# A change to a kernel

A Trainium2 kernel in raw Bass. Each change is traced through the code before it is run; then its result is given, and at the end why.

## The inputs

From the reference program:

~~~python
D_MODEL = 1024
BATCH = 1
SEQ = 512
DEPTH = 1
DEC_BATCH = 8
DEC_SEQ = 1
PAST_LEN = 2048
PAGE_SIZE = 128
HEAD_DIM = D_MODEL // 16
NSA_HEADS = 8
NSA_KV_HEADS = 2
NSA_GROUP = NSA_HEADS // NSA_KV_HEADS
MLSTM_HEADS = 4
POOL_GROUPS = 4
NSA_W = NSA_HEADS * HEAD_DIM
KV_W = NSA_KV_HEADS * HEAD_DIM
MLSTM_W = MLSTM_HEADS * HEAD_DIM
POOL_W = POOL_GROUPS * HEAD_DIM
MIX_W = NSA_W + MLSTM_W + POOL_W
IN_SPLITS = (NSA_W, 6 * KV_W, 3 * NSA_HEADS, 3 * MLSTM_W, 2 * MLSTM_HEADS, MLSTM_W, POOL_W)
IN_W = NSA_W + 6 * KV_W + 3 * NSA_HEADS + 3 * MLSTM_W + 2 * MLSTM_HEADS + MLSTM_W + POOL_W
CMP_STRIDE = 16
CMP_LEN = 2 * CMP_STRIDE
SLC_BLOCK = 64
SLC_RATIO = SLC_BLOCK // CMP_STRIDE
N_SEL = 16
WINDOW = 512
Q_BLOCK = 128
MLSTM_CHUNK = 64
POOL_WINDOWS = (2, 4, 8, 16)
POOL_STATE = 15
D_FF = 2816
FFN_CONV = 3
RMS_EPS = 1e-6
NEG = -1e30
FORCE = 1e6
kernel_name = 'hybrid_nsa_mlstm_pool_decoder_step'
~~~

The reference program's inputs, by name, type and shape:

~~~text
x_prompt: float32 [1, 512, 1024]
x_sample: float32 [8, 1, 1024]
cache_k: float32 [1, 160, 128, 2, 2, 64]
cache_v: float32 [1, 160, 128, 2, 2, 64]
cache_win_k: float32 [1, 8, 512, 2, 64]
cache_win_v: float32 [1, 8, 512, 2, 64]
state_mlstm_C: float32 [1, 8, 4, 64, 64]
state_mlstm_n: float32 [1, 8, 4, 64]
state_mlstm_m: float32 [1, 8, 4]
state_pool: float32 [1, 8, 15, 256]
state_ffn_conv: float32 [1, 8, 2, 5632]
page_table: int32 [8, 16]
c_prompt: float32 [1, 1024]
c_sample: float32 [8, 1024]
norm1_g: float32 [1, 1024]
norm2_g: float32 [1, 1024]
ada_w: float32 [1, 1024, 6144]
ada_b: float32 [1, 6144]
w_in: float32 [1, 1024, 2592]
nsa_cmp_pos: float32 [1, 2, 32, 64]
nsa_cmp_w: float32 [1, 2, 64, 64]
nsa_cmp_b: float32 [1, 2, 64]
mlstm_gate_b: float32 [1, 8]
pool_w: float32 [1, 4, 64, 64]
pool_scale: float32 [1, 256]
w_out: float32 [1, 1024, 1024]
ffn_w_up: float32 [1, 1024, 5632]
ffn_conv_w: float32 [1, 3, 5632]
ffn_conv_b: float32 [1, 5632]
ffn_w_down: float32 [1, 2816, 1024]
final_g: float32 [1024]
~~~

## The kernel

This version passes the check below. Parts that the changes do not touch are left out, as marked.

~~~python
from contextlib import ExitStack
import numpy as np
import concourse.bass as bass
from concourse import mybir
F32 = mybir.dt.float32
F32R = mybir.dt.float32r
I32 = mybir.dt.int32
ALU = mybir.AluOpType
ACT = mybir.ActivationFunctionType
AX = mybir.AxisListType.X
P = 128
D = 1024
KD = D // P
S = 512
NB = 8
T = S + NB
ST = S // P
HD = 64
G = 4
NH = 8
PAGE = 128
NPG = 16
NPHYS = 160
HALF = NPG // 2
NCB = 127
NCP = S // 16 - 1
NSB = 33
NSEL = 16
NCAND = NSB - 3
FF = 2816
FC = FF // P
SCALE = HD ** -0.5
NEG = -1e30
EPS = 1e-6
(T_Q, T_KC, T_VC, T_KS, T_KW, T_MK, T_MQ, T_MO, T_PU, T_G, T_VS, T_VW, T_MV) = (0, 4, 5, 6, 7, 8, 10, 12, 14, 16, 17, 18, 19)
N_IN = 21
# ... lines 37 to 39 left out
TH = T // 2
EARLY = 16
EARLY_GROUP = [i // 4 for i in range(EARLY)]
EXTRA = 3
RAW = 3
# ... lines 45 to 68 left out
PART1, PART2 = plan()
N_A = 16 + N_IN
# ... lines 71 to 75 left out
NSLOT = CHUNK0[-1] // KD
# ... lines 77 to 99 left out
PLACE = places()
BEFORE = [max((o for o in range(g) if PLACE[o] == PLACE[g]), default=None) for g in range(NSLOT)]
# ... lines 102 to 125 left out
def trunk_kernel(nc, xT, wst, par_d, con_d, hot_d, ltri_d, pt_d, cacheA, cacheV, winK, winV, mC, mst, plst, ffst,
                 o_y, o_fm, o_vn, o_st, o_snv, o_wk, o_wv, o_C, o_m, o_pool, o_sC, o_sn, o_sm, o_spool, o_ffp, o_ffs):
    with ExitStack() as ctx:
        def sb(name, shape, dt=F32):
            return ctx.enter_context(nc.sbuf_tensor(name, shape, dt))
        def sem(name):
            return ctx.enter_context(nc.semaphore(name))
# ... lines 133 to 136 left out
        mix = arena[:, 0:4160].rearrange("p (k n) -> p k n", k=KD)
# ... lines 138 to 140 left out
        pT = big[:, 0:17 * T].rearrange("p (t n) -> p t n", t=17)
# ... lines 142 to 151 left out
        vn = sb("vn", [P, ST, 2 * P])
# ... lines 153 to 166 left out
        sall = sall_all[0:64, :]
        scm = sb("scm", [64, P])
# ... lines 169 to 181 left out
        sn, gN, _, smr, cst = lay(27464, [1152, 96, 260, 214, 1024])
        gN = gN.rearrange("p (i n) -> p i n", i=ST)
        tmpv = cst
        KEEP = 4160
        kN, wj, dt_, wk, hN, _, stS = lay(KEEP, [1024, 1024, 1024, 512, 1024, 3 * D, 520])
# ... lines 187 to 190 left out
        bc = [dt_[:, 0], dt_[:, 1], hN[:, 0:S].rearrange("p (i n) -> p i n", i=ST), hN[:, S:2 * S].rearrange("p (i n) -> p i n", i=ST)]
        hN = hN.rearrange("p (i n) -> p i n", i=ST)
# ... lines 193 to 200 left out
        grow, mro, _, md, pc, psum4, t16, res, mds, ee, arg, dec, fin, own, wsel = lay_x(
            0, [S, S, HOT, 2 * S, 2 * (S + 16), 4 * 32, 32, 260, 16, 16, 24, 6, 12, 4, 32])
        every, shm = arena[0:8, 28712:28712 + 152], smr[:, 0:HD]
        cs, pick = pc[:, S + 16:2 * S + 32], arena[0:8, 2192:2192 + 71]
        ctmp, tmp, pc = xf[:, 0:D], pc[:, 0:S], pc[:, 0:32 * 32]
        md = md.rearrange("p (t n) -> p t n", t=2)
        mds = mds.rearrange("p (t n) -> p t n", t=2)
# ... lines 208 to 221 left out
        pc = pc.rearrange("p (u n) -> p u n", n=32)
        swin, ptS = lay(12480 + 17 * T + NB * S, [520, (NPG + ST + 3) * 64])
        rank, simp, sel, ltri = lay(0, [NCAND * NCAND, 136, 4 * 32, 1024])
        sel = sel[0:64, :].rearrange("p (a n) -> p a n", a=4)
# ... lines 226 to 244 left out
        mx = sb("mx", [P, 4, 32])
# ... lines 246 to 257 left out
        bmax = arena[0:64, 28904:28944]
        strips = [slice(32 * j, 32 * j + 32) for j in range(4)]
        sg = sb("sg", [64, 4])
        ssx = sb("ssx", [64, 16])
        ps = ctx.enter_context(nc.psum_tensor("ps", [P, 8, 512], F32))
        def con_(name, a=0, b=None, rows=P):
            at, n = CON[name]
            return con[0:rows, at + a:at + (n if b is None else b)]
        def par_(name, a=0, b=None, lo=0, hi=P):
            at, n = PAR[name]
            return par[lo:hi, at + a:at + (n if b is None else b)]
        ident = con_("ident")
# ... lines 270 to 275 left out
        slot_done = sem("slot_done")
# ... lines 277 to 279 left out
        side_landed, ltri_landed = sem("side_landed"), sem("ltri_landed")
# ... lines 281 to 287 left out
        rec_landed = sem("rec_landed")
        ffst_landed = sem("ffst_landed")
        memset_done = sem("memset_done")
        early_out, state_out, end_out = sem("early_out"), sem("state_out"), sem("end_out")
# ... lines 292 to 300 left out
        comp_done, pooled_ready = sem("comp_done"), sem("pooled_ready")
        blocks_done, blocks_evac = sem("blocks_done"), sem("blocks_evac")
        cmp_scored, cmp_evac, sst_moved = sem("cmp_scored"), sem("cmp_evac"), [sem(f"sst_moved{i}") for i in range(2)]
        cwT_done, cwT_evac, wq_done, qw_ready, scm_ready = (sem("cwT_done"), sem("cwT_evac"), sem("wq_done"), sem("qw_ready"),
                                                            sem("scm_ready"))
        kn_T, sn_T, g_T, kn_evac, sn_evac, g_exp = (sem("kn_T"), sem("sn_T"), sem("g_T"), sem("kn_evac"),
                                                    sem("sn_evac"), sem("g_exp"))
        az_ready, ln_ready, rows_ready, r_T, rt_evac = (sem("az_ready"), sem("ln_ready"), sem("rows_ready"), sem("r_T"),
# ... lines 309 to 311 left out
        spread = nc.dram_tensor("gate_rows", (4, S), F32).ap()
        bc_landed, mscore_done, dmask_done, dt_done, w_done = ([sem(f"bc_landed{i}") for i in range(2)], sem("mscore_done"), sem("dmask_done"),
                                                             sem("dt_done"), sem("w_done"))
        num_done, num_evac, hT_done, mmix_ready = sem("num_done"), sem("num_evac"), sem("hT_done"), sem("mmix_ready")
        saz_ready, sln_ready, sexp_in, sexp_ready, srec_ready = (
            sem("saz_ready"), sem("sln_ready"), sem("sexp_in"), sem("sexp_ready"), sem("srec_ready"))
        shm_ready, shT_done = sem("shm_ready"), sem("shT_done")
        csc_done, pcx_ready, pcx_exp, pc_ready = sem("csc_done"), sem("pcx_ready"), sem("pcx_exp"), sem("pc_ready")
        qk_done, mx_ready, p_exp, p_ready, t_done = sem("qk_done"), sem("mx_ready"), sem("p_exp"), sem("p_ready"), sem("t_done")
        pt_act, pt_dve, pv_done, o_evac = sem("pt_act"), sem("pt_dve"), sem("pv_done"), sem("o_evac")
# ... lines 322 to 330 stand in the diff
        y_ready, silu_in, silu_out, x_ready, out_ready = (sem("y_ready"), sem("silu_in"), sem("silu_out"), sem("x_ready"),
                                                          sem("out_ready"))
        dve_step = sem("dve_step")
        def item_ready(eng, n):
            c = CHUNK0[n + 1]
            if c % KD == 0:
                eng.wait_ge(slot_done, c // KD)
            else:
                eng.wait_ge(item_done, sum(CHUNK0[i + 1] % KD != 0 for i in range(n + 1)))
        def raw_slot(g):
            kind, i = PLACE[g]
            return raw[:, i] if kind == "raw" else {"early": early, "extra": extra, "late": late}[kind][i].rearrange("p (k n) -> p k n", k=KD)
# ... lines 343 to 346 left out
        def landed(g):
            kind, i = PLACE[g]
            if kind in ("early", "late"):
                return early_landed[EARLY_GROUP[i]]
            return {"raw": raw_landed, "extra": extra_landed}[kind][i]
# ... lines 352 to 357 left out
        def windows_moved(eng):
            eng.wait_ge(wsc_evac, 3)
# ... lines 360 to 364 left out
        def _(sp):
            def load_slot(g):
                old = BEFORE[g]
                if old in SPLIT:
                    sp.wait_ge(lo_ready, SPLIT.index(old) + 1)
                elif old is not None:
                    sp.wait_ge(slot_done, old + 1)
                sp.dma_start(raw_slot(g), wst[g, :, :].rearrange("p (k n) -> p k n", k=KD)).then_inc(landed(g), 16)
# ... lines 373 to 391 left out
            for g in [*range(4), 16, 17, *range(4, 12), 18, *range(12, 16), *range(19, N_A + RAW)]:
                if g == 19:
# ... lines 394 to 396 left out
                    sp.wait_ge(slot_done, 8)
                    load_half(0)
                    half = 1
                load_slot(g)
                if g == 24:
                    sp.wait_ge(rest_landed, 48)
                    sp.dma_start(vc[NCB:P, :, :], par_("bv", hi=1).unsqueeze(1).broadcast_to([1, NB, P])).then_inc(side_landed, 16)
# ... lines 404 to 425 stand in the diff
                        sp.dma_start(vpages[b % 4 // 2][:, b % 2, half * HALF + j, :],
# ... lines 427 to 438 stand in the diff
            sp.wait_ge(pool_ready, 1)
            sp.dma_start(o_spool, zs[:, :, :, 1:16]).then_inc(state_out, 16)
            sp.wait_ge(mmix_ready, 1)
# ... lines 442 to 450 stand in the diff
            for b in range(2, NB):
                sp.wait_ge(spv_done, b - 1)
                load_window(b)
                if b + 2 < NB:
                    load_values(b + 2)
                if b == 5:
                    sp.wait_ge(srec_ready, 1)
                    sp.dma_start(o_sC, cst[:, :]).then_inc(state_out, 16)
                    sp.dma_start(o_sn, smr[0:32, 146:210]).then_inc(state_out, 16)
# ... lines 460 to 463 left out
            g0 = len(PART1) + RAW
            for g in range(g0, g0 + 6):
                load_slot(g)
                if g == g0 + 3:
                    sp.wait_ge(early_out, 16 * 5)
# ... lines 469 to 525 left out
        def _(pe):
# ... lines 527 to 656 left out
            pe.wait_ge(blocks_evac, NB)
# ... lines 658 to 663 left out
            pe.wait_ge(rows_ready, 1)
# ... lines 665 to 673 left out
            pe.wait_ge(pooled_ready, NB + 1)
            mm(ps[:, 6, 0:NCP], par_("cw", 0, P), pooled[:, 0, 0:NCP], start=True, stop=True)
            for j in range(4):
                mm(ps[strips[j], 6, P:2 * P], pooled[:, 1, 0:32], par_("cw", P, 2 * P), start=True, stop=False)
# ... lines 678 to 709 stand in the diff
                pe.wait_ge(rt_evac, 1)
                pe.wait_ge(blocks_evac, NB + 1)
                for c in range(4 * ST):
                    r, i = c // ST, c % ST
                    at = (c % 8) * 2 * NCP
                    last = mm(ps[:, r // 2, at:at + 2 * NCP], pT[:, r, i * P:(i + 1) * P], kct[:, 64:64 + 2 * NCP],
                              start=True, stop=True)
                last.then_inc(csc_done, 1)
            def window_scores(q):
                if q == 0:
                    pe.wait_ge(win_landed, 32)
                    pe.wait_ge(imp_moved, 1)
                else:
                    pe.wait_ge(wsc_evac, q)
                for j in range(4):
                    last = mm(ps[strips[j], 7, :], qs[:, 4 * q:4 * q + 4, :], kwin[:, 4 * q + j, :], start=True, stop=True)
                last.then_inc(wsc_done, 1)
            def chunk_scores(hh):
                r, t = hr[hh % 2], hh // 2
                if hh >= 2:
                    pe.wait_ge(w_done, hh - 1)
                else:
                    pe.wait_ge(kn_evac, 1)
                for c in range(ST):
                    col = slice(c * P, (c + 1) * P)
                    last = mm(ps[:, 4 + hh % 2, col], pT[r, T_MK + t, col], pT[r, T_MQ + t, col], start=True, stop=True)
                last.then_inc(mscore_done, 1)
            NUM = (6, 0)
            def inside(hh):
# ... lines 739 to 744 stand in the diff
                for c in range(ST):
                    mm(ps[:, NUM[hh % 2], c * 65:c * 65 + 65], wj[:, hh % 2, c, :], vm[:, c, hh, :], start=True, stop=True)
                for c in range(ST):
                    last = mm(ps[hr[hh % 2], 1, c * 65:c * 65 + 65], wk[:, hh % 2, c, :], vm[:, c, hh, :], start=True, stop=True)
                last.then_inc(u_done, 1)
# ... lines 750 to 756 left out
            def window_rows():
                pe.wait_ge(wsc_evac, 2)
                for q in range(2):
                    last = mm(ps[32 * q:32 * q + 32, 7, :], wsel[:, :], sst[:, q * S:(q + 1) * S], start=True, stop=True)
                last.then_inc(wsc_done, 1)
            def triple(g):
                if g:
                    pe.wait_ge(ada_copied, g)
                for i in range(3):
                    n = N_A + 3 * g + i
                    raw_wait(pe, n)
                    for k in range(KD):
                        last = mm(ps[strips[k % 4], 2, i * P:(i + 1) * P], sc[:, k, :], raw_slot(n)[:, k, :], start=(k < 4), stop=(k >= 4))
                    last.then_inc(slot_done, 1)
            def triple_turn(g):
                pe.wait_ge(ada_copied, g + 1)
                if g == 0:
                    pe.wait_ge(g_exp, 1)
                for i in range(3):
# ... lines 776 to 826 stand in the diff
                for c in range(NPG):
                    nc.tensor.transpose(ps[:, 4 + c // 8, (c % 8) * 64:(c % 8 + 1) * 64], sall[:, c * P:(c + 1) * P],
                                        ident[0:64, 0:64])
                for c in range(ST):
                    nc.tensor.transpose(ps[:, 6, c * 64:(c + 1) * 64], swin[0:64, c * P:(c + 1) * P], ident[0:64, 0:64])
                nc.tensor.transpose(ps[:, 7, 0:64], scm[:, :], ident[0:64, 0:64])
                nc.tensor.transpose(ps[0:NB, 7, 64:128], sall[:, NPG * P:NPG * P + NB], ident[0:64, 0:64])
                nc.tensor.transpose(ps[0:NB, 7, 128:192], swin[0:64, S:S + NB], ident[0:64, 0:64]).then_inc(spT_done, 1)
            def scores(u):
                hq, i, r = UNITS[u]
                n, t = (i + 1) * P, (T_KS, T_KW)[r]
                if u >= 2:
                    pe.wait_ge(p_exp, u - 1)
# ... lines 840 to 846 stand in the diff
                last.then_inc(qk_done, 1)
            def flip(u):
                hq, i, r = UNITS[u]
                pe.wait_ge(p_ready, u + 1)
                pe.wait_ge(p_pool, u + 1)
                if u == 0:
                    pe.wait_ge(pc_ready, 1)
# ... lines 854 to 937 left out
        def _(act):
            A = nc.scalar.activation
            chain = [0]
            def link(ins):
                chain[0] += 1
                ins.then_inc(act_step, 1)
                act.wait_ge(act_step, chain[0])
# ... lines 945 to 1000 left out
            def step(ev):
                if ev[0] == "lin":
# ... lines 1003 to 1008 left out
                    scale = SCALE if T_MK <= t < T_MK + 2 else 1.0
                    two = ps[:, 2 * (n % 2):2 * (n % 2) + 2, 0:TH]
# ... lines 1011 to 1047 left out
                elif ev[0] == "slc":
# ... lines 1049 to 1051 left out
                    if b >= 2 and s == 0:
                        act.wait_ge(sst_moved[b % 2], 64 * (b // 2))
                    at = b % 2 * S + s * 256
                    A(sst[:, at:at + 256], ps[:, 6, s * 256:s * 256 + 256], ACT.Identity).then_inc(slc_evac, 1)
                    if s:
                        if b >= 2:
                            act.wait_ge(cmp_scored, b - 1)
                        A(scs[:, b % 2, :], ps[:, 4, b % 2 * P:b % 2 * P + P], ACT.Identity).then_inc(cmp_evac, 1)
                        act.wait_ge(slc_evac, 2 * b + 2)
                        for j in range(4):
                            r = 32 * j + b % 4 * 8
                            act.dma_start(sall[8 * b:8 * b + 8, 0:2048].rearrange("p (s j n) -> p s j n", s=2, j=4)[:, :, j, :],
                                          sst[r:r + 8, b % 2 * S:b % 2 * S + S].rearrange("p (s n) -> p s n", s=2)).then_inc(sst_moved[b % 2], 16)
                elif ev[0] == "blocks":
                    act.wait_ge(blocks_done, ev[1] + 1)
                    A(vc[0:NCB, ev[1], :], ps[0:NCB, 5, 0:P], ACT.Identity).then_inc(blocks_evac, 1)
                elif ev == ("cmp", NB - 1):
                    act.wait_ge(cmp_scored, NB)
                    A(scm[:, 0:NCB], ps[0:64, 7, 0:NCB], ACT.Identity, bias=ssx[:, 14:15]).then_inc(scm_ready, 1)
                elif ev == ("rows",):
                    act.wait_ge(az_ready, 1)
                    link(A(lfo[0:4, :], lfo[0:4, :], ACT.Exp, scale=-1.0))
# ... lines 1074 to 1079 stand in the diff
            last.then_inc(kn_evac, 1)
            act.wait_ge(sn_T, 1)
# ... lines 1082 to 1089 stand in the diff
            act.wait_ge(blocks_done, NB + 1)
            for g in range(2):
                A(kct[hr[g], 64 + g * NCP:64 + (g + 1) * NCP], ps[hr[g], 6, 0:NCP], ACT.Identity, bias=par_("bk", lo=hr[g].start, hi=hr[g].stop))
            A(vcp[:, :], ps[:, 6, P:2 * P], ACT.Identity).then_inc(blocks_evac, 1)
            act.wait_ge(g_T, 1)
            A(gN[:, :, :], ps[:, 3, :].rearrange("p (i n) -> p i n", i=ST)[:, :, 64:88], ACT.Exp, scale=-1.0).then_inc(g_exp, 1)
            act.wait_ge(rt_evac, 1)
            def weights(hh):
                act.wait_ge(dmask_done, hh + 1)
                for c in range(ST):
                    last = A(dt_[:, hh % 2, c, :], dt_[:, hh % 2, c, :], ACT.Exp, bias=rT[:, c, 0, hh:hh + 1])
                last.then_inc(dt_done, 1)
            def window_read(q):
                act.wait_ge(wsc_done, q + 1)
                if q == 0:
# ... lines 1105 to 1112 stand in the diff
                    A(dec[hr[a], t, :], arg[hr[a], t, 0, a, :], ACT.Exp)
                A(fin[:, t, :, :], arg[:, t, 1, :, :], ACT.Exp).then_inc(inter_ready, 1)
            def triple_read(g):
                act.wait_ge(slot_done, N_A + 3 * g + 3)
# ... lines 1117 to 1150 stand in the diff
                if k >= 3:
                    v = k - 3
                    n = (UNITS[v][1] + 1) * P
                    act.wait_ge(t_done, v + 1)
                    if v >= 2:
                        act.wait_ge(pv_done, v - 1)
                    A(prT[:, v % 2, :, 0:n], ps[:, 4:6, 0:n], ACT.Identity).then_inc(pt_act, 1)
                if k < NU:
                    n = (UNITS[k][1] + 1) * P
                    act.wait_ge(mx_ready, k + 1)
                    for g in range(2):
                        last = A(pr[k % 3][:, g, 0:n], ps[:, 2 * (k % 2) + g, 0:n], ACT.Exp,
                                 bias=nmx[:, k % 2, g:g + 1], accum_out=sm[:, k % 2, g:g + 1])
                    last.then_inc(p_exp, 1)
                if k == 7:
                    act.wait_ge(saz_ready, 1)
                    link(A(mv[:, 4:5], mv[:, 4:5], ACT.Exp, scale=-1.0))
                    A(mv[:, 4:5], mv[:, 4:5], ACT.Ln, bias=1.0).then_inc(sln_ready, 1)
# ... lines 1169 to 1184 left out
            for m, (kind, t, _) in enumerate(PART2):
# ... lines 1186 to 1207 left out
                elif kind == "up":
# ... lines 1209 to 1223 left out
                    A(yab[:, b, :], zb[:, b, 2:T + 2], ACT.Identity, bias=par_("conv_b", t, t + 1),
                      scale=par_("conv_w", 3 * t + 2, 3 * t + 3)).then_inc(y_ready, 1)
# ... lines 1226 to 1244 left out
        def _(dve):
            V = nc.vector
            chain = [0]
            def link(ins):
                chain[0] += 1
                ins.then_inc(dve_step, 1)
                dve.wait_ge(dve_step, chain[0])
# ... lines 1252 to 1358 left out
            def group_mod(c):
# ... lines 1360 to 1366 left out
                two = slice(2 * c, 2 * c + 2)
                link(V.scalar_tensor_tensor(ab[:, two, :], mod[:, 8 + 2 * c:10 + 2 * c, :], 1.0,
                                            par_("g1", 2 * c, 2 * c + 2).unsqueeze(2).broadcast_to([P, 2, 9]), ALU.add, ALU.mult))
            def group_normed(c):
                two = slice(2 * c, 2 * c + 2)
# ... lines 1372 to 1402 left out
            for b in range(NB):
# ... lines 1404 to 1407 left out
                V.tensor_tensor(pooled[:, b % 2, 0:NCB], poolA.rearrange("p k n -> p (k n)")[:, 0:NCB],
                                poolB.rearrange("p k n -> p (k n)")[:, 1:NCB + 1], ALU.add).then_inc(pooled_ready, 1)
                dve.wait_ge(pooled_ready, b + 1)
# ... lines 1411 to 1416 left out
                elif b == 4:
                    gate_sums()
                elif b == 5:
# ... lines 1420 to 1425 stand in the diff
            V.tensor_tensor(pooled[:, :, 0:NCP], psum4[:, :, 0, 0:NCP], psum4[:, :, 1, 1:NCP + 1], ALU.add).then_inc(pooled_ready, 1)
            def masked_rows(hh):
                dve.wait_ge(bc_landed[hh // 2], 32)
                V.tensor_copy(ee[:, hh, :], bc[hh][:, :, P - 1]).then_inc(bc_evac, 1)
                dve.wait_ge(bc_evac, hh + 1)
                V.tensor_tensor(dt_[:, hh % 2, :, :], bc[hh], con_("ct").unsqueeze(1).broadcast_to([P, ST, P]), ALU.add).then_inc(dmask_done, 1)
            def exponents(t):
                dve.wait_ge(bc_evac, 2 * t + 2)
                dve.wait_ge(rt_evac, 1)
                two = slice(2 * t, 2 * t + 2)
# ... lines 1436 to 1438 left out
            def weighted(hh):
                dve.wait_ge(dt_done, hh + 1)
                dve.wait_ge(mscore_done, hh + 1)
                dve.wait_ge(kn_evac, 1)
                if hh >= 2:
                    dve.wait_ge(u_done, hh - 1)
                V.tensor_tensor(wj[:, hh % 2, :, :], ps[:, 4 + hh % 2, :].rearrange("p (i n) -> p i n", i=ST), dt_[:, hh % 2, :, :], ALU.mult)
                V.tensor_tensor(wk[:, hh % 2, :, :], kN[:, hh // 2, :, hr[hh % 2]],
                                dt_[:, hh % 2, :, P - 1].unsqueeze(2).broadcast_to([P, ST, HD]), ALU.mult).then_inc(w_done, 1)
                dve.wait_ge(w_done, hh + 1)
            def states(t):
                dve.wait_ge(u_done, 2 * t + 2)
                dve.wait_ge(inter_ready, t + 1)
                link(V.tensor_copy(stS[:, t, 0, :], ps[:, 1, 0:65]))
                for c in range(1, ST):
                    last = V.scalar_tensor_tensor(stS[:, t, c, :], stS[:, t, c - 1, :], dec[:, t, c - 1:c], ps[:, 1, c * 65:c * 65 + 65],
                                                  ALU.mult, ALU.add)
                    if c < ST - 1:
                        link(last)
                last.then_inc(st_ready, 1)
                dve.wait_ge(st_ready, t + 1)
            def head_result(hh):
# ... lines 1461 to 1467 left out
                link(V.reciprocal(d4[:, 4:8], d4[:, 4:8]))
                V.tensor_tensor(hN[:, :, hh * HD:(hh + 1) * HD], res[:, :, 0:HD], d4[:, 4:8].unsqueeze(2).broadcast_to([P, ST, HD]),
                                ALU.mult).then_inc(num_evac, 1)
                dve.wait_ge(num_evac, hh + 1)
# ... lines 1472 to 1481 stand in the diff
                link(V.reciprocal(sg[:, 0:3], sg[:, 0:3]))
            def samples_cmp_weights():
                dve.wait_ge(sx_out, 1)
                link(V.reciprocal(ssx[:, 9:10], ssx[:, 2:3]))
                V.tensor_scalar(scm[:, 0:NCB], scm[:, 0:NCB], ssx[:, 9:10], None, ALU.mult).then_inc(imp_in, 1)
            def samples_window_max():
                windows_moved(dve)
                link(V.tensor_reduce(ssx[:, 3:4], swin[0:64, 0:T], AX, ALU.max))
                V.tensor_scalar(ssx[:, 4:5], ssx[:, 3:4], -SCALE, None, ALU.mult).then_inc(sx_in, 1)
            q_, k_, v_ = smr[:, 0:64], smr[:, 64:128], smr[:, 128:144]
            def samples_gates():
                dve.wait_ge(rec_landed, 16)
# ... lines 1494 to 1502 left out
                link(V.tensor_tensor(mv[:, 2:3], mv[:, 1:2], par_("mm"), ALU.add))
# ... lines 1504 to 1506 left out
                V.tensor_scalar(mv[:, 10:11], mv[:, 3:4], -1.0, None, ALU.mult).then_inc(sexp_in, 1)
            def samples_new():
                dve.wait_ge(snew_done, 1)
# ... lines 1510 to 1516 stand in the diff
                madd = con_("cadd").rearrange("p (i n) -> p i n", i=ST).unsqueeze(1).broadcast_to([P, 2, ST, NCP])
                for g in range(2):
                    for half in range(2):
                        s4 = ps[:, half, 0:16 * NCP].rearrange("p (a i m) -> p a i m", a=2, i=ST)[:, :, :, g * NCP:(g + 1) * NCP]
# ... lines 1521 to 1527 stand in the diff
                    .then_inc(pcx_ready, 1)
            dve.wait_ge(scm_ready, 1)
            samples_cmp_max()
            dve.wait_ge(pooled_ready, NB + 1)
            link(V.memset(every[:, :], 0.0))
            link(V.memset(pick[:, :], 0.0))
            link(V.memset(swin[0:64, 0:1], NEG))
            V.tensor_copy(every[:, 24:152].rearrange("p (e n) -> p e n", e=4)[:, :, 0:8], ident[0:8, 0:8].unsqueeze(1).broadcast_to([8, 4, 8]))
            V.tensor_copy(pick[:, 7:71:8], ident[0:8, 0:8])
            link(V.tensor_reduce(own[:, :], ident.rearrange("p (a n) -> p a n", a=4), AX, ALU.add))
# ... lines 1538 to 1620 stand in the diff
            def sample_columns():
                dve.wait_ge(spT_done, 1)
                V.tensor_copy(ptS[:, 0:NPG, :].rearrange("p (a c) r -> p a (c r)", a=2), ps[:, 4:6, :])
                V.tensor_copy(ptS[:, NPG:NPG + ST, :].rearrange("p c r -> p (c r)"), ps[:, 6, 0:256])
# ... lines 1625 to 1659 left out
            for k in range(NU + 5):
                if k < NU:
                    hq, i, r = UNITS[k]
                    two = ps[:, 2 * (k % 2):2 * (k % 2) + 2, :]
# ... lines 1664 to 1858 left out
    pw = np.zeros((P, 2, P), np.float32)
# ... lines 1860 to 1867 left out
    put("mm", np.tile(np.asarray(w["state_mlstm_m"])[0].T.reshape(32, 1), (4, 1)))
# ... lines 1869 to 1931 left out
~~~

## The check

Each version is built for the chip and then run in the instruction-level simulator with its race detector on. The run must end, and the outputs must be finite and agree with the reference within bounds. A version can fail by a data race, a semaphore race, a deadlock, NaN or inf, wrong values, a read of memory that it has not written, or a refusal by the build. The simulator fills memory that was never written with NaN and refuses most reads of bytes that still belong to an earlier tile.

## Change 1, to the kernel above

~~~diff
--- before.py
+++ after.py
@@ -322,9 +322,9 @@
         fac_ready, p_pool = sem("fac_ready"), sem("p_pool")
         u_done, st_ready, arg_ready, inter_ready = sem("u_done"), sem("st_ready"), sem("arg_ready"), sem("inter_ready")
         ada_copied, ada_turned, mods_ready = sem("ada_copied"), sem("ada_turned"), sem("mods_ready")
-        pool_ready, pool_mm, side_mix = sem("pool_ready"), sem("pool_mm"), sem("side_mix")
+        pool_ready, pool_mm = sem("pool_ready"), sem("pool_mm")
         snew_done, wsc_done, wsc_evac, sg_exp = sem("snew_done"), sem("wsc_done"), sem("wsc_evac"), sem("sg_exp")
-        gates_done, imp_moved = sem("gates_done"), sem("imp_moved")
+        imp_moved = sem("imp_moved")
         sx_in, sx_out, imp_in, imp_done, sp_ready, spT_done, spT_evac = (
             sem("sx_in"), sem("sx_out"), sem("imp_in"), sem("imp_done"), sem("sp_ready"), sem("spT_done"), sem("spT_evac"))
         spv_done, soT_done, mix_ready = sem("spv_done"), sem("soT_done"), sem("mix_ready")
@@ -404,22 +404,26 @@
                 if g == 19 or (half >= 2 and half < 2 * NB and g >= half + 22):
                     load_half(half)
                     half += 1
+            sp.wait_ge(rows_ready, 1)
+            sp.dma_start(spread, mro[0:4, :]).then_inc(side_landed, 16)
             sp.wait_ge(comp_done, 2 * NB)
             sp.wait_ge(slc_scored, 2 * NB)
             for b in range(0, NB, 4):
                 sp.dma_start(kwin[:, b:b + 4, :], winK[:, b:b + 4, :]).then_inc(win_landed, 16)
             sp.wait_ge(pooled_ready, NB)
             sp.dma_start(ltri[0:64, :], ltri_d).then_inc(ltri_landed, 16)
-            sp.wait_ge(rows_ready, 1)
-            sp.dma_start(spread, mro[0:4, :]).then_inc(side_landed, 16)
             sp.wait_ge(side_landed, 32)
             sp.wait_ge(slot_done, N_A)
-            for hh in range(2):
-                sp.dma_start(bc[hh], spread[hh:hh + 1, :].broadcast_to([P, S]).rearrange("p (i n) -> p i n", i=ST)).then_inc(bc_landed[0], 16)
+            def load_rows(hh):
+                sp.dma_start(bc[hh], spread[hh:hh + 1, :].broadcast_to([P, S]).rearrange("p (i n) -> p i n", i=ST)).then_inc(bc_landed[hh // 2], 16)
+            load_rows(0)
+            load_rows(1)
             for g in range(N_A + RAW, N_A + RAW + EXTRA):
                 load_slot(g)
-            for hh in range(2, 4):
-                sp.dma_start(bc[hh], spread[hh:hh + 1, :].broadcast_to([P, S]).rearrange("p (i n) -> p i n", i=ST)).then_inc(bc_landed[1], 16)
+            load_rows(2)
+            load_rows(3)
+            for g in range(N_A + RAW + EXTRA, len(PART1) + RAW):
+                load_slot(g)
             def load_values(b):
                 for half in range(2):
                     for j, pg in enumerate(page_numbers(2 * b + half)):
@@ -427,12 +431,15 @@
                                      cacheV[bass.ds(pg, 1), :, :].rearrange("a p n -> (a p) n")).then_inc(vcache_landed[b % 4], 16)
             def load_window(b):
                 sp.dma_start(vwin[:, b % 2], winV[:, b]).then_inc(vwin_landed[b % 2], 16)
+            sp.dma_start(o_fm, pT[:, T_KC:T_MK, 0:S]).then_inc(early_out, 16)
+            sp.dma_start(o_vn, vn[:, :, :]).then_inc(early_out, 16)
             sp.wait_ge(wsc_done, 2)
             load_values(0)
+            sp.wait_ge(slot_done, len(PART1))
+            load_window(0)
+            sp.dma_start(cst[:, :], mC).then_inc(rec_landed, 16)
             load_values(1)
-            sp.dma_start(cst[:, :], mC).then_inc(rec_landed, 16)
-            sp.dma_start(o_fm, pT[:, T_KC:T_MK, 0:S]).then_inc(early_out, 16)
-            sp.dma_start(o_vn, vn[:, :, :]).then_inc(early_out, 16)
+            load_window(1)
             sp.dma_start(o_st, sT[:, :, :]).then_inc(early_out, 16)
             sp.dma_start(o_snv, sn[0:NB, 7 * P:9 * P]).then_inc(early_out, 16)
             sp.dma_start(o_pool, pT[:, T_PU:T_PU + 2, S - 15:S]).then_inc(early_out, 16)
@@ -442,9 +449,6 @@
             for a in range(2):
                 sp.dma_start(o_C[:, a::2, :], stS[hr[a], :, ST - 1, :]).then_inc(state_out, 16)
             sp.dma_start(o_m, mout[0:4, 0:1]).then_inc(state_out, 16)
-            sp.wait_ge(slot_done, len(PART1))
-            load_window(0)
-            load_window(1)
             sp.wait_ge(early_out, 16 * 5)
             load_values(2)
             load_values(3)
@@ -678,32 +682,26 @@
             for j in range(4):
                 last = mm(ps[strips[j], 6, P:2 * P], con_("ones", 0, 32, 1), par_("bv", hi=1), start=False, stop=True)
             last.then_inc(blocks_done, 1)
-            def gate_columns():
-                pe.wait_ge(sn_evac, 1)
-                pe.wait_ge(blocks_evac, NB + 1)
-                pe.wait_ge(pooled_ready, NB + 2)
-                for h in range(NH):
-                    last = mm(ps[0:64, 6, 400:403], pick[:, 7 - h:71 - h], sn[0:NB, 6 * P + 64 + 3 * h:6 * P + 67 + 3 * h],
-                              start=(h == 0), stop=(h == NH - 1))
-                last.then_inc(gates_done, 1)
             def block_sums():
                 pe.wait_ge(imp_in, 1)
                 pe.wait_ge(scm_ready, 1)
                 mm(ps[0:64, 7, 0:NCB], con_("grp", rows=64), scm[:, 0:NCB], start=True, stop=True).then_inc(imp_done, 1)
             def sample_rows():
-                pe.wait_ge(sg_exp, 1)
+                pe.wait_ge(sn_evac, 1)
+                pe.wait_ge(blocks_evac, NB + 1)
+                pe.wait_ge(pooled_ready, NB + 2)
                 mm(ps[0:64, 6, 384:384 + NB], qs[:, :, :], sT[:, T_KS, :], start=True, stop=True)
                 mm(ps[0:64, 6, 384 + NB:384 + 2 * NB], qs[:, :, :], sT[:, T_KW, :], start=True, stop=True)
                 for hh in range(4):
                     sel = every[:, 24 - 8 * hh:24 - 8 * hh + P]
-                    two = sn[0:NB, 0:512].rearrange("p (t h d) -> p t h d", t=2, h=4)[:, :, hh, :]
-                    mm(ps[:, 6, 0:P].rearrange("p (t d) -> p t d", t=2), sel, two, start=(hh == 0), stop=(hh == 3))
+                    three = sn[0:NB, 0:768].rearrange("p (t h d) -> p t h d", t=3, h=4)[:, :, hh, :]
+                    mm(ps[:, 6, 0:192].rearrange("p (t d) -> p t d", t=3), sel, three, start=(hh == 0), stop=(hh == 3))
                 for hh in range(4):
                     sel = every[:, 24 - 8 * hh:24 - 8 * hh + P]
-                    mm(ps[:, 6, P:P + 2], sel, sn[0:NB, 6 * P + hh:6 * P + hh + 33:32], start=(hh == 0), stop=(hh == 3))
-                for hh in range(4):
-                    sel = every[:, 24 - 8 * hh:24 - 8 * hh + P]
-                    last = mm(ps[:, 6, P + 2:P + 66], sel, sn[0:NB, 512 + hh * HD:512 + (hh + 1) * HD], start=(hh == 0), stop=(hh == 3))
+                    mm(ps[:, 6, 192:194], sel, sn[0:NB, 6 * P + hh:6 * P + hh + 33:32], start=(hh == 0), stop=(hh == 3))
+                for h in range(NH):
+                    last = mm(ps[0:64, 6, 400:403], pick[:, 7 - h:71 - h], sn[0:NB, 6 * P + 64 + 3 * h:6 * P + 67 + 3 * h],
+                              start=(h == 0), stop=(h == NH - 1))
                 last.then_inc(snew_done, 1)
             def compressed_scores():
                 pe.wait_ge(sn_evac, 1)
@@ -739,6 +737,7 @@
                 pe.wait_ge(w_done, hh + 1)
                 if hh == 0:
                     pe.wait_ge(pcx_ready, 1)
+                    pe.wait_ge(sg_exp, 1)
                 if hh >= 2:
                     pe.wait_ge(num_evac, hh - 1)
                     pe.wait_ge(st_ready, 1)
@@ -776,51 +775,56 @@
                     at = (3 * g + i) * 9
                     last = mm(ps[:, 3, at:at + 9], modg[:, g % 2, i * P:(i + 1) * P], fold[:, 0:9], start=True, stop=True)
                 last.then_inc(ada_turned, 1)
+            def pooled_mix():
+                pe.wait_ge(pool_ready, 1)
+                pe.wait_ge(w_done, 4)
+                pe.wait_ge(wsc_evac, 3)
+                for t in range(2):
+                    mm(ps[:, 4 + t, :], par_("pw", t * P, (t + 1) * P), md[:, t, :], start=True, stop=True)
+                    last = mm(ps[:, 7, t * NB:(t + 1) * NB], par_("pw", t * P, (t + 1) * P), mds[:, t, :], start=True, stop=True)
+                last.then_inc(pool_mm, 1)
+            def head_turns():
+                pe.wait_ge(num_evac, 4)
+                for t in range(2):
+                    for i in range(ST):
+                        last = nc.tensor.transpose(ps[:, t, i * P:(i + 1) * P], hN[:, i, t * P:(t + 1) * P], ident)
+                last.then_inc(hT_done, 1)
+            block_sums()
             triple(0)
+            sample_rows()
+            chunk_scores(0)
             compressed_scores()
-            gate_columns()
-            chunk_scores(0)
-            sample_rows()
-            block_sums()
             chunk_scores(1)
+            triple(1)
             triple_turn(0)
+            inside(0)
+            triple(2)
+            chunk_scores(2)
+            inside(1)
             window_scores(0)
-            triple(1)
-            inside(0)
+            triple_turn(1)
+            triple(3)
+            chunk_scores(3)
             window_scores(1)
-            chunk_scores(2)
-            triple_turn(1)
-            window_rows()
-            inside(1)
-            triple(2)
-            chunk_scores(3)
-            triple_turn(2)
-            triple(3)
             across(0)
             across(1)
+            triple(4)
+            triple_turn(2)
+            window_rows()
+            triple(5)
             triple_turn(3)
-            triple(4)
             inside(2)
+            triple(6)
             triple_turn(4)
             inside(3)
-            triple(5)
+            pooled_mix()
+            triple(7)
             across(2)
             across(3)
             triple_turn(5)
-            triple(6)
-            pe.wait_ge(pool_ready, 1)
-            pe.wait_ge(num_evac, 4)
-            for t in range(2):
-                mm(ps[:, t, :], par_("pw", t * P, (t + 1) * P), md[:, t, :], start=True, stop=True)
-                last = mm(ps[:, 6, t * NB:(t + 1) * NB], par_("pw", t * P, (t + 1) * P), mds[:, t, :], start=True, stop=True)
-            last.then_inc(pool_mm, 1)
             triple_turn(6)
-            for t in range(2):
-                for i in range(ST):
-                    last = nc.tensor.transpose(ps[:, 4 + t, i * P:(i + 1) * P], hN[:, i, t * P:(t + 1) * P], ident)
-            last.then_inc(hT_done, 1)
-            triple(7)
             triple_turn(7)
+            head_turns()
             def sample_flips():
                 pe.wait_ge(mmix_ready, 1)
                 pe.wait_ge(sp_ready, 1)
@@ -840,7 +844,7 @@
                 elif u == 1:
                     pe.wait_ge(mods_ready, 1)
                 else:
-                    pe.wait_ge(side_mix, 1)
+                    pe.wait_ge(mmix_ready, 1)
                 for g in range(2):
                     last = mm(ps[:, 2 * (u % 2) + g, 0:n], pT[hr[g], hq, i * P:(i + 1) * P], pT[hr[g], t, 0:n],
                               start=True, stop=True)
@@ -1074,6 +1078,8 @@
                     A(lfo[0:4, :], lfo[0:4, :], ACT.Ln, bias=1.0).then_inc(ln_ready, 1)
             for ev in [("lin", 16), ("lin", 17)] + EVENTS:
                 step(ev)
+            act.wait_ge(sx_in, 1)
+            A(scm[:, 0:NCB], scm[:, 0:NCB], ACT.Exp, bias=ssx[:, 1:2], scale=SCALE, accum_out=ssx[:, 2:3]).then_inc(sx_out, 1)
             act.wait_ge(kn_T, 1)
             for t in range(2):
                 last = A(kN[:, t, :, :], ps[:, 4 + t, :].rearrange("p (i n) -> p i n", i=ST), ACT.Identity)
@@ -1082,8 +1088,6 @@
             r4 = ps[:, 1, P:P + ST * 96].rearrange("p (i g n) -> p i g n", i=ST, g=3)
             A(rT[:, :, :, :], r4[:, :, :, 0:4], ACT.Identity)
             A(enm[:, :, :], r4[:, :, 1, 0:4], ACT.Exp, scale=-1.0).then_inc(rt_evac, 1)
-            act.wait_ge(sx_in, 1)
-            A(scm[:, 0:NCB], scm[:, 0:NCB], ACT.Exp, bias=ssx[:, 1:2], scale=SCALE, accum_out=ssx[:, 2:3]).then_inc(sx_out, 1)
             A(sn[0:NB, 0:512], ps[0:NB, 0, :], ACT.Identity)
             last = A(sn[0:NB, 6 * P:7 * P], ps[0:NB, 1, 0:P], ACT.Identity)
             last.then_inc(sn_evac, 1)
@@ -1105,8 +1109,6 @@
                     for moved in sst_moved:
                         act.wait_ge(moved, 64 * NB // 2)
                 A(sst[:, q * S:(q + 1) * S], ps[:, 7, :], ACT.Identity).then_inc(wsc_evac, 1)
-            def load_weights(g):
-                act.dma_start(raw_slot(g), wst[g, :, :].rearrange("p (k n) -> p k n", k=KD)).then_inc(landed(g), 16)
             def factors(t):
                 act.wait_ge(arg_ready, t + 1)
                 for a in range(2):
@@ -1117,34 +1119,31 @@
                 if g >= 2:
                     act.wait_ge(ada_turned, g - 1)
                 A(modg[:, g % 2, :], ps[:, 2, 0:3 * P], ACT.Identity).then_inc(ada_copied, 1)
-                for n in range(N_A + 3 * g, N_A + 3 * g + 3):
-                    if n in BEFORE:
-                        load_weights(BEFORE.index(n))
+            weights(0)
             triple_read(0)
-            weights(0)
-            act.wait_ge(gates_done, 1)
+            weights(1)
+            act.wait_ge(snew_done, 1)
             A(sg[:, 0:3], ps[0:64, 6, 400:403], ACT.Exp, scale=-1.0).then_inc(sg_exp, 1)
-            weights(1)
             factors(0)
-            window_read(0)
             triple_read(1)
             weights(2)
-            window_read(1)
+            triple_read(2)
             weights(3)
             factors(1)
-            act.wait_ge(wsc_done, 3)
-            A(swin[0:64, 1:S], ps[0:64, 7, 1:S], ACT.Identity).then_inc(wsc_evac, 1)
-            triple_read(2)
-            act.wait_ge(pcx_ready, 1)
+            window_read(0)
+            triple_read(3)
+            act.wait_ge(pcx_ready, 2)
             A(pc[:, :, 0:NCP], pc[:, :, 0:NCP], ACT.Exp).then_inc(pcx_exp, 1)
-            triple_read(3)
+            window_read(1)
             act.wait_ge(sx_in, 2)
             A(sall[:, :], sall[:, :], ACT.Exp, bias=ssx[:, 7:8], scale=SCALE, accum_out=ssx[:, 8:9]).then_inc(sx_out, 1)
             triple_read(4)
+            act.wait_ge(wsc_done, 3)
+            A(swin[0:64, 1:S], ps[0:64, 7, 1:S], ACT.Identity).then_inc(wsc_evac, 1)
+            triple_read(5)
+            triple_read(6)
             act.wait_ge(sx_in, 3)
             A(swin[0:64, 0:T], swin[0:64, 0:T], ACT.Exp, bias=ssx[:, 4:5], scale=SCALE, accum_out=ssx[:, 5:6]).then_inc(sx_out, 1)
-            triple_read(5)
-            triple_read(6)
             triple_read(7)
             NU = len(UNITS)
             for k in range(NU + 3):
@@ -1420,6 +1419,11 @@
                     prompt_sums(1)
                 elif b == 6:
                     gate_maxima()
+            def samples_block_max():
+                for moved in sst_moved:
+                    dve.wait_ge(moved, 64 * NB // 2)
+                V.tensor_reduce(bmax[:, 0:32], sall[:, 0:NPG * P].rearrange("p (n k) -> p n k", k=64), AX, ALU.max)
+            samples_block_max()
             dve.wait_ge(blocks_done, NB)
             dve.wait_ge(cmp_evac, NB)
             link(V.memset(kct[:, 64:64 + 2 * NCP], 0.0))
@@ -1472,10 +1476,6 @@
             def samples_cmp_max():
                 link(V.tensor_reduce(ssx[:, 0:1], scm[:, 0:NCB], AX, ALU.max))
                 V.tensor_scalar(ssx[:, 1:2], ssx[:, 0:1], -SCALE, None, ALU.mult).then_inc(sx_in, 1)
-            def samples_block_max():
-                for moved in sst_moved:
-                    dve.wait_ge(moved, 64 * NB // 2)
-                V.tensor_reduce(bmax[:, 0:32], sall[:, 0:NPG * P].rearrange("p (n k) -> p n k", k=64), AX, ALU.max)
             def samples_output_gates():
                 dve.wait_ge(sg_exp, 1)
                 link(V.tensor_scalar(sg[:, 0:3], sg[:, 0:3], 1.0, None, ALU.add))
@@ -1510,7 +1510,8 @@
                 link(V.tensor_tensor(sall[:, NPG * P:NPG * P + NB], ps[0:64, 6, 384:384 + NB], con_("newm", rows=64), ALU.add))
                 V.tensor_copy(bmax[:, 32:40], sall[:, NPG * P:NPG * P + NB])
                 V.tensor_copy(smr[:, 0:P], ps[:, 6, 0:P])
-                V.tensor_copy(smr[:, 144:210], ps[:, 6, P:P + 66])
+                V.tensor_copy(smr[:, 146:210], ps[:, 6, P:P + 64])
+                V.tensor_copy(smr[:, 144:146], ps[:, 6, 192:194])
                 link(V.tensor_tensor(swin[0:64, S:T], ps[0:64, 6, 384 + NB:384 + 2 * NB], con_("newm", rows=64), ALU.add))
             def prompt_cmp_scores():
                 dve.wait_ge(csc_done, 1)
@@ -1521,7 +1522,9 @@
                         u = 16 * g + 8 * half
                         p4 = pc[:, u:u + 8, 0:NCP].rearrange("p (a i) n -> p a i n", a=2)
                         last = V.tensor_tensor(p4, s4, madd, ALU.add)
-                link(last)
+                last.then_inc(pcx_ready, 1)
+            def prompt_cmp_max():
+                dve.wait_ge(pcx_ready, 1)
                 link(V.tensor_reduce(mx[:, 0, :], pc[:, :, 0:NCP], AX, ALU.max))
                 link(V.tensor_scalar(mx[:, 0, :], mx[:, 0, :], NEG / 10, None, ALU.max))
                 V.tensor_tensor(pc[:, :, 0:NCP], pc[:, :, 0:NCP], mx[:, 0, :].unsqueeze(2).broadcast_to([P, 32, NCP]), ALU.subtract)\
@@ -1538,83 +1541,94 @@
             link(V.tensor_tensor(wsel.rearrange("p (a n) -> p a n", a=4), fold[:, :].rearrange("p (a n) -> p a n", a=4),
                                  own.unsqueeze(2).broadcast_to([P, 4, 8]), ALU.mult))
             V.memset(inter[:, 0, :], 0.0).then_inc(pooled_ready, 1)
+            link(V.memset(simp[0:64, :], 0.0))
+            link(V.memset(sel[:, 2, :], 0.0))
+            link(V.tensor_tensor_scan(sel[:, 3, 0:NCAND], con_("ones", 0, NCAND, 64), con_("ones", 0, NCAND, 64), 0.0, ALU.add, ALU.mult))
             def samples_block_sums():
-                link(V.memset(simp[0:64, :], 0.0))
-                link(V.memset(sel[:, 2, :], 0.0))
-                link(V.tensor_tensor_scan(sel[:, 3, 0:NCAND], con_("ones", 0, NCAND, 64), con_("ones", 0, NCAND, 64), 0.0, ALU.add, ALU.mult))
                 dve.wait_ge(imp_done, 1)
                 V.tensor_copy(simp[0:64, 1:1 + NCB], ps[0:64, 7, 0:NCB]).then_inc(imp_moved, 1)
-            def samples_selection():
+            rk = rank[0:64, :].rearrange("p (j i) -> p j i", j=NCAND)
+            def samples_compare():
                 dve.wait_ge(imp_moved, 1)
                 link(V.tensor_reduce(sel[:, 0, 0:NCAND], simp[0:64, 4:124].rearrange("p (n r) -> p n r", r=4), AX, ALU.add))
                 link(V.tensor_tensor(sel[:, 0, 0:NCAND], sel[:, 0, 0:NCAND], simp[0:64, 8:125:4], ALU.add))
                 s_i = sel[:, 0, 0:NCAND].unsqueeze(1).broadcast_to([64, NCAND, NCAND])
                 s_j = sel[:, 0, 0:NCAND].unsqueeze(2).broadcast_to([64, NCAND, NCAND])
-                rk = rank[0:64, :].rearrange("p (j i) -> p j i", j=NCAND)
                 link(V.tensor_tensor(rk, s_i, s_j, ALU.is_ge))
                 dve.wait_ge(ltri_landed, 16)
                 link(V.tensor_tensor(rk, rk, below, ALU.mult))
                 link(V.tensor_reduce(sel[:, 0, 0:NCAND], rk, AX, ALU.add))
+            def samples_ranks():
                 link(V.tensor_reduce(sel[:, 1, 0:NCAND], rk.rearrange("p j i -> p i j"), AX, ALU.add))
                 link(V.tensor_tensor(sel[:, 0, 0:NCAND], sel[:, 0, 0:NCAND], sel[:, 1, 0:NCAND], ALU.subtract))
                 link(V.tensor_tensor(sel[:, 0, 0:NCAND], sel[:, 0, 0:NCAND], sel[:, 3, 0:NCAND], ALU.subtract))
                 link(V.tensor_scalar(sel[:, 2, 1:1 + NCAND], sel[:, 0, 0:NCAND], float(NSEL - NSB) - 0.5, NEG, ALU.is_gt, ALU.mult))
+            def samples_selection():
                 s3 = sall[:, 0:NPG * P].rearrange("p (n k) -> p n k", k=64)
                 V.tensor_tensor(s3, s3, sel[:, 2, 0:32].unsqueeze(2).broadcast_to([64, 32, 64]), ALU.add)
                 link(V.tensor_tensor(bmax[:, 0:32], bmax[:, 0:32], sel[:, 2, 0:32], ALU.add))
                 link(V.tensor_reduce(ssx[:, 6:7], bmax[:, :], AX, ALU.max))
                 V.tensor_scalar(ssx[:, 7:8], ssx[:, 6:7], -SCALE, None, ALU.mult).then_inc(sx_in, 1)
+            def samples_weights(r):
+                dve.wait_ge(sx_out, 2 + r)
+                n, buf = ((8, sall[:, :]), (5, swin[0:64, 0:T]))[r]
+                link(V.reciprocal(ssx[:, 10 + r:11 + r], ssx[:, n:n + 1]))
+                link(V.tensor_tensor(ssx[:, 12 + r:13 + r], ssx[:, 10 + r:11 + r], sg[:, 1 + r:2 + r], ALU.mult))
+                return V.tensor_scalar(buf, buf, ssx[:, 12 + r:13 + r], None, ALU.mult)
+            def prompt_gates():
+                dve.wait_ge(g_exp, 1)
+                link(V.tensor_scalar(gN[:, :, :], gN[:, :, :], 1.0, None, ALU.add))
+                link(V.reciprocal(gN[:, :, :], gN[:, :, :]))
+            def prompt_cmp_weights():
+                dve.wait_ge(pcx_exp, 1)
+                link(V.tensor_reduce(mx[:, 1, :], pc[:, :, 0:NCP], AX, ALU.add))
+                link(V.tensor_scalar(mx[:, 1, :], mx[:, 1, :], float(np.finfo(np.float32).tiny), None, ALU.max))
+                link(V.reciprocal(mx[:, 2, :], mx[:, 1, :]))
+                g0 = gN[:, :, 0:22:3].rearrange("p i h -> p h i")
+                link(V.tensor_tensor(mx[:, 3, :].rearrange("p (h i) -> p h i", h=NH), mx[:, 2, :].rearrange("p (h i) -> p h i", h=NH),
+                                     g0, ALU.mult))
+                V.tensor_tensor(pc[:, :, 0:NCP], pc[:, :, 0:NCP], mx[:, 3, :].unsqueeze(2).broadcast_to([P, 32, NCP]), ALU.mult)\
+                    .then_inc(pc_ready, 1)
+            def pooled_result():
+                dve.wait_ge(pool_mm, 1)
+                windows_moved(dve)
+                for t in range(2):
+                    V.tensor_scalar(mix[:, 6 + t, 0:S], ps[:, 4 + t, :], par_("pool_s", t, t + 1), None, ALU.mult)
+                    V.tensor_scalar(mix[:, 6 + t, S:T], ps[:, 7, t * NB:(t + 1) * NB], par_("pool_s", t, t + 1), None, ALU.mult)
+            samples_cmp_weights()
             masked_rows(0)
             masked_rows(1)
             exponents(0)
-            samples_cmp_weights()
+            samples_block_sums()
+            samples_compare()
+            samples_new()
+            weighted(0)
             prompt_cmp_scores()
-            weighted(0)
-            samples_new()
-            samples_block_sums()
+            samples_ranks()
             weighted(1)
             masked_rows(2)
             masked_rows(3)
             exponents(1)
-            samples_block_max()
+            prompt_cmp_max()
+            weighted(2)
+            states(0)
             samples_selection()
-            states(0)
-            weighted(2)
-            samples_window_max()
             weighted(3)
             head_result(0)
             head_result(1)
-            states(1)
+            samples_window_max()
             samples_output_gates()
             link(V.tensor_scalar(scm[:, :], scm[:, :], sg[:, 0:1], None, ALU.mult))
-            dve.wait_ge(g_exp, 1)
-            link(V.tensor_scalar(gN[:, :, :], gN[:, :, :], 1.0, None, ALU.add))
-            link(V.reciprocal(gN[:, :, :], gN[:, :, :]))
+            prompt_gates()
+            samples_weights(0)
+            prompt_cmp_weights()
+            states(1)
+            pooled_result()
             head_result(2)
             head_result(3)
-            dve.wait_ge(pcx_exp, 1)
-            link(V.tensor_reduce(mx[:, 1, :], pc[:, :, 0:NCP], AX, ALU.add))
-            link(V.tensor_scalar(mx[:, 1, :], mx[:, 1, :], float(np.finfo(np.float32).tiny), None, ALU.max))
-            link(V.reciprocal(mx[:, 2, :], mx[:, 1, :]))
-            g0 = gN[:, :, 0:22:3].rearrange("p i h -> p h i")
-            link(V.tensor_tensor(mx[:, 3, :].rearrange("p (h i) -> p h i", h=NH), mx[:, 2, :].rearrange("p (h i) -> p h i", h=NH),
-                                 g0, ALU.mult))
-            V.tensor_tensor(pc[:, :, 0:NCP], pc[:, :, 0:NCP], mx[:, 3, :].unsqueeze(2).broadcast_to([P, 32, NCP]), ALU.mult)\
-                .then_inc(pc_ready, 1)
+            samples_weights(1).then_inc(sp_ready, 1)
             dve.wait_ge(hT_done, 1)
-            windows_moved(dve)
-            V.tensor_tensor(mix[:, 4:6, 0:S], ps[:, 4:6, :], pT[:, T_MO:T_MO + 2, 0:S], ALU.mult).then_inc(mmix_ready, 1)
-            dve.wait_ge(pool_mm, 1)
-            for t in range(2):
-                V.tensor_scalar(mix[:, 6 + t, 0:S], ps[:, t, :], par_("pool_s", t, t + 1), None, ALU.mult)
-                last = V.tensor_scalar(mix[:, 6 + t, S:T], ps[:, 6, t * NB:(t + 1) * NB], par_("pool_s", t, t + 1), None, ALU.mult)
-            last.then_inc(side_mix, 1)
-            dve.wait_ge(sx_out, 3)
-            for r, (n, buf) in enumerate(((8, sall[:, :]), (5, swin[0:64, 0:T]))):
-                link(V.reciprocal(ssx[:, 10 + r:11 + r], ssx[:, n:n + 1]))
-                link(V.tensor_tensor(ssx[:, 12 + r:13 + r], ssx[:, 10 + r:11 + r], sg[:, 1 + r:2 + r], ALU.mult))
-                last = V.tensor_scalar(buf, buf, ssx[:, 12 + r:13 + r], None, ALU.mult)
-            last.then_inc(sp_ready, 1)
+            V.tensor_tensor(mix[:, 4:6, 0:S], ps[:, 0:2, :], pT[:, T_MO:T_MO + 2, 0:S], ALU.mult).then_inc(mmix_ready, 1)
             dve.wait_ge(ada_turned, TRIPLES)
             V.tensor_tensor(mod[:, 16:40, :], ps[:, 3, 0:216].rearrange("p (t c) -> p t c", c=9),
                             par_("ada_b", 16, 40).unsqueeze(2).broadcast_to([P, 24, 9]), ALU.add).then_inc(mods_ready, 1)
~~~

### Trace

**1. Hunks in order.**
- Semaphores: `side_mix` and `gates_done` go.
- SP: the `spread` DMA moves ahead of the `comp_done` wait. `load_rows` replaces the two bc loops. Slots `N_A + RAW + EXTRA` to `len(PART1) + RAW - 1` move from ACT to SP. `o_fm` and `o_vn` move up, as do both windows. `cst` and `load_values(1)` move behind `slot_done` at `len(PART1)`.
- PE: `gate_columns` folds into `sample_rows` (bank 6). `inside(0)` gains `sg_exp`. `pooled_mix` (banks 4, 5, 7) and `head_turns` (banks 0, 1) are new. The schedule is reordered, and `scores(0)` waits for `mmix_ready`.
- ACT: the scm Exp moves up, `load_weights` goes, the list is reordered, and `pcx_ready` is awaited at 2.
- DVE: `samples_block_max` moves to just after the pooling loop. Some smr columns are copied in two parts. `prompt_cmp_max` and the selection are split. simp and sel are set earlier, and pooled, gate and weight work is moved.

**2. Removed semaphores.** Do waits survive on either one? `scores` now uses `mmix_ready`. The ACT gate read now follows `act.wait_ge(snew_done, 1)`. No printed wait on the old names remains.

**3. SP order.** N_A = 16 + 21 = 37. Can `rows_ready` depend on a later SP load? The page loop runs to g = 39; `g >= half + 22` admits half 15 at g = 37, so all sixteen halves are issued before it. The gate work sits in the DVE pooling loop (`gate_sums` at b = 4, `gate_maxima` at b = 6), which those loads feed. `side_landed` still reaches 32 from the bv row and the spread.

Slots 40–42 go out, then 43 upward through `load_slot`, which waits `slot_done` at `old + 1`. These need only PE triples. The following loop starts at `g0 = len(PART1) + RAW`, so the two ranges meet without overlap.

**4. Triples against ACT.** PE `triple(g)` needs ada_copied g, and ACT `triple_read(g)` needs ada_turned g - 1.
- First trips: triple(0), read(0), triple(1), turn(0), inside(0), triple(2). read(2) needs turn(0), already issued.
- Middle: read(3) needs triple(3) and turn(1). PE has both before `window_scores(1)`, which needs wsc_evac 1; ACT does `window_read(0)` before read(3). read(4) needs turn(2), and PE issues triple(4) then turn(2). `window_rows` needs wsc_evac 2, and ACT does `window_read(1)` before read(4).
- Last: read(7) needs turn(5); PE issues triple(7), the two across calls, then turn(5). turn(7) follows read(7).

No cycle appears here.

**5. DVE against both.** `block_sums` needs imp_in. DVE gives it after sx_out 1, and ACT now makes sx_out before its kn_T wait, so PE is not needed in between. `weighted(2)` needs u_done 1 (inside(0)), which needs w_done 1, pcx_ready 1 and sg_exp. pcx_ready 1 comes from `prompt_cmp_scores`, ahead of it on DVE. `states(0)` needs inside(1), which needs w_done 2.

`samples_window_max` needs wsc_evac 3. ACT reaches that after sx_in 2, set by the earlier `samples_selection`. `states(1)` needs inside(3), which needs num_evac 2 and w_done 4, both earlier on DVE. `pooled_result` needs `pooled_mix`, right behind inside(3). `samples_weights(1)` needs sx_out 3, whose sx_in 3 came earlier. `head_turns` needs num_evac 4, set before `dve.wait_ge(hT_done, 1)`. The body of `across` is left out, so its waits rest unseen.

**6. pcx_ready at two values.** The score add makes 1 and the subtraction makes 2, both on DVE. `prompt_cmp_max` waits for 1 before reducing. PE at 1 may overwrite banks 0 and 1, since the scores are already in pc. ACT at 2 gets the subtracted pc. Sound.

**7. sample_rows arithmetic.** `three` is 3 × 4 × 64 = 768 columns; each hh moves 192 values to columns 0:192. Gates go to 192:194, rows to 384:400, output gates to 400:403. Does a `start` spoil an open group? Every four- or eight-step group ends before the next starts, so clearing the bank's bits hurts none.

The smr targets: old source 130:194 went to 146:210, now 128:192 does; the gate pair goes to 144:146. The mapping is preserved. sn columns 512:768 have an unseen writer, and the old code read the same ones.

**8. Bank 6 readers.** After snew_done, ACT reads `ps[0:64, 6, 400:403]` while DVE `samples_new` reads 384:400, 0:128 and more. Does anything order the two? DVE waits on sg_exp only later, in `samples_output_gates`. So nothing orders them. The Trainium skill's PSUM page counts two engines reading one bank and quadrant together as a collision. Neither access writes, and the columns differ, so no value depends on their order in the program. This stays open as a risk. PE's next bank 6 write, `inside(0)`, waits for `sg_exp` and for w_done 1, which follows `samples_new`; that side closes.

**9. Other banks.** Bank 7: `block_sums` follows scm_ready, `window_scores(0)` follows imp_moved, `pooled_mix` follows wsc_evac 3. Banks 4 and 5: `chunk_scores(2)` waits w_done 1, chunk 3 waits 2, `pooled_mix` waits 4. Banks 0 and 1: `head_turns` waits num_evac 4, after `states(1)` in DVE order; `scores(0)` waits mmix_ready, after DVE's read. Bank 3 and `mods_ready` are unchanged.

**10. Early memsets and bmax.** simp is 900:1036 and sel 1036:1164; ltri starts at 1164, pick at 2192. They do not overlap, provided lay uses the arena. mro would overlap simp only if `lay_x` were the same store; but then md would also meet ltri unless HOT were large, and the helper lines are left out. bmax 28904:28944 lies beyond every's end, 28864. Its writer `samples_block_max` waits 64 × 4 = 256 on each sst_moved, four DMAs of 16 for each of four b. Earlier owners of those bytes are unseen.

**11. Moved outputs and loads.** `early_out` still counts five. cst now lands later than before. vwin lands before mmix_ready; its place is left out, and it keeps its `slot_done` guard. `pooled_result` writes mix columns 3120:4160, above pick's end, and keeps `windows_moved(dve)`.

**12. Weighing.** The semaphore walk ends without a cycle, values keep their columns, and each PSUM overwrite traced is guarded. The riskiest new access is ACT's gate read in bank 6. Its overwrite is closed by `pe.wait_ge(sg_exp, 1)`, while its overlap with DVE's reads has no closing line. If the detector counts two reads of a bank as a conflict, B would come first. As these are reads only, a pass is forecast, with that doubt kept.

Verdict before the run: it passes the check (chance of passing: 57 in 100).

### Result

The version failed with a data race.

~~~text
PsumBankConflict: PSUM bank conflict (core 0): Activation READ(ps) and the earlier DVE READ(ps) both use PSUM bank 6, partitions 0-31, and nothing orders them: the earlier instruction is DVE instruction #198 and engine Activation is only synchronized with DVE instructions through #189.
Prior Instruction I-11014 : DVE TensorTensor wait:S[snew_done]>=1 out=[dt.float32@arena_set+32264:[[32272, 64], [1, 8]]] in=[dt.float32@ps_set+3456:[[4096, 64], [1, 8]], dt.float32@con_set+986:[[994, 64], [1, 8]]] op=AluOpType.add  update:S[dve_step]++1
Current Instruction I-9687 : ACT Activation wait:S[snew_done]>=1 out=[dt.float32@sg_set:[[4, 64], [1, 3]]] in=[dt.float32@ps_set+3472:[[4096, 64], [1, 3]], 0, -1, 0] func=ActivationFunctionType.Exp  update:S[sg_exp]++1
~~~

## Trying a fix

Step 8 found it: ACT's `sg` Exp (I-9687) and DVE's `samples_new` add (I-11014, #198) both read bank 6, partitions 0-31, after `snew_done` 1, ACT knowing DVE only through #189. `samples_new` must wait for `sg_exp`.

~~~diff
--- before.py
+++ after.py
@@ -1508,4 +1508,5 @@
             def samples_new():
                 dve.wait_ge(snew_done, 1)
+                dve.wait_ge(sg_exp, 1)
                 link(V.tensor_tensor(sall[:, NPG * P:NPG * P + NB], ps[0:64, 6, 384:384 + NB], con_("newm", rows=64), ALU.add))
                 V.tensor_copy(bmax[:, 32:40], sall[:, NPG * P:NPG * P + NB])
~~~

The gate Exp then completes before any DVE read of bank 6. No cycle forms: ACT needs `dmask_done` 2, the first triple and `snew_done`, and DVE issues both masks before `samples_new`, while PE reaches `snew_done` without it. No count changes. The main doubt is a hidden second fault in later reordered parts, such as the early window loads or `across`, whose lines are partly left out. Chance of passing: 73 in 100.

The patched version failed with a data race.

~~~text
RaceCondition: Single-core race (core 0)
WRITE(arena) without proper synchronization with prior op WRITE(arena) which is DVE instruction #277, but this WRITE is only synchronized with DVE instructions through #248. The current op is SDMA packets on HWDGE queue of SP (qSPDynamicHW) engines 0,1,2,3,4,5,6,7,8,9,10,11,12,13,14,15 (#232 on engine 0).
Prior Instruction I-11181 : DVE TensorTensor wait:S[dve_step]>=130 out=[dt.float32@arena_set+7872:[[32272, 128], [256, 4], [1, 64]]] in=[dt.float32@x_set+3776:[[4160, 128], [65, 4], [1, 64]], dt.float32@d4_set+4:[[8, 128], [1, 4], [0, 64]]] op=AluOpType.mult  update:S[num_evac]++1
[cut]
~~~

### A second try, on top of the first

The first race no longer stops the run; a second one that it hid shows. The prior op writes arena 7872 and increments `num_evac`. KEEP 4160 plus 1024 + 1024 + 1024 + 512 puts `hN` at 7744, so 7872 is head 2: `head_result(2)`, DVE #277. The later SP DMA knows DVE only through #248; the text is cut before its name. Its likely source is `load_window(0)` or `load_window(1)`: the change moved both from behind `mmix_ready` to behind `slot_done` at `len(PART1)`. PE ends `triple(7)` without waiting for `num_evac` 4, so that count does not cover heads 2 and 3. `vwin`, whose place is left out, likely shares `hN`. `mmix_ready` follows `hT_done`, hence both the writes and PE's transposes. Both windows return behind it; the neighbouring `load_values(1)` earlier needed only `wsc_done` 2.

~~~diff
--- before.py
+++ after.py
@@ -437,8 +437,6 @@
             load_values(0)
             sp.wait_ge(slot_done, len(PART1))
-            load_window(0)
             sp.dma_start(cst[:, :], mC).then_inc(rec_landed, 16)
             load_values(1)
-            load_window(1)
             sp.dma_start(o_st, sT[:, :, :]).then_inc(early_out, 16)
             sp.dma_start(o_snv, sn[0:NB, 7 * P:9 * P]).then_inc(early_out, 16)
@@ -450,4 +448,6 @@
                 sp.dma_start(o_C[:, a::2, :], stS[hr[a], :, ST - 1, :]).then_inc(state_out, 16)
             sp.dma_start(o_m, mout[0:4, 0:1]).then_inc(state_out, 16)
+            load_window(0)
+            load_window(1)
             sp.wait_ge(early_out, 16 * 5)
             load_values(2)
~~~

Behind `mmix_ready` the window DMAs follow every head result and PE's reads of `hN`, as in the passing kernel, and the earlier `slot_done` wait still holds in SP order. Each semaphore gets the same increments, and nothing before `mmix_ready` appears to need a window. The risk is that the cut message meant another load, or that a later fault still hides; the rest of the kernel beyond this point is largely unchanged. Chance of passing: 77 in 100.

The patched version passed the check.

The run confirms both orders in the simulator; the patched version was not run on a chip. Waiting for `sg_exp` cures the bank 6 conflict, and moving the windows behind `mmix_ready` ends the arena race. The second patch moves only the two window loads, so the racing DMA was one of them or both. That `vwin` shares `hN` was a guess at left-out lines, and neither window was tested alone. Given up are the gate read's overlap with `samples_new` and the early window loads. `pe.wait_ge(sg_exp, 1)` in `inside(0)` is now redundant, since `w_done` 1 follows `samples_new`.

## Why change 1 failed

The deciding rule is on the Trainium skill's PSUM page: two engines in one bank and quadrant conflict, reads against reads included. In the original kernel, `sample_rows` began with `pe.wait_ge(sg_exp, 1)`. ACT's gate read therefore finished before PE raised `snew_done` and DVE read the bank.

The second fault has its own rule: a DMA that overwrites bytes which an engine still writes has to wait for an event that follows those writes. Slots being consumed, as `slot_done` counts, says nothing of the later head results. Before the change, SP's program order put both window loads behind its wait for `mmix_ready`.

By the PSUM page, overlapping ACT and DVE reads raise `PSUM_COLLISION` and mostly return wrong data, so on a chip the run would report an error, most likely with wrong values, when the reads coincide (not run).

The trace in hindsight. Step 8 found the exact pair, "nothing orders them", and cited the PSUM page's rule that two reads collide. It then set against this that "Neither access writes, and the columns differ". Neither point matters: the rule goes by bank and quadrant, and both reads start at partition 0 of bank 6.

Step 12 went wrong by keeping this as a doubt and forecasting a pass because "these are reads only". An unordered pair that the cited page calls an error should have decided for a failure.

Step 2 checked removed semaphore names only. The diff also shows `pe.wait_ge(sg_exp, 1)` leaving `sample_rows`; asking what that wait ordered leads to the first fault. Its new place in `inside(0)` guards only PE's next write.

Step 11 saw that "vwin lands before mmix_ready" and let the kept `slot_done` guard stand for the lost one. With the buffer's place left out, the loss of a wait that covered the head results and their transposes was a risk to weigh; step 12 does not mention it. The patched version restores that wait for both windows.

The recounted numbers of steps 3, 7 and 10 hold.

To carry over. Accesses by two engines to one PSUM bank and quadrant have to be ordered, even when both only read and the columns differ; check this wherever two engines come to wait on one semaphore. For each wait that leaves a block, or that a load is moved ahead of, name the accesses on other engines that it ordered.
